# Weaving the middle feed-forward column groups and moving the next corner pass's Winograd sums into the woven group

A Trainium2 kernel in raw Bass, reviewed for correctness before it was run.

## The reference

~~~python
import math
import jax, jax.numpy as jnp
from jax import lax
import numpy as np
D_MODEL = 1024
BATCH = 1
SEQ = 512
DEPTH = 2
MEM_LEN = 256
N_EVEN = (DEPTH + 1) // 2
N_ODD = DEPTH // 2
MIX_WIDTH = D_MODEL
EPS = 1e-6
Q_BLOCK = 128
HGRN_DIM = 128
HGRN_WIDTH = MIX_WIDTH // 2
HGRN_HEADS = HGRN_WIDTH // HGRN_DIM
HGRN_CHUNK = 64
DIFF_WIDTH = MIX_WIDTH - HGRN_WIDTH
DIFF_HEADS = 4
DIFF_V_DIM = DIFF_WIDTH // DIFF_HEADS
DIFF_QK_DIM = DIFF_V_DIM // 2
FOX_WIDTH = MIX_WIDTH // 2
FOX_HEADS = 8
FOX_DIM = FOX_WIDTH // FOX_HEADS
CONV_CH = MIX_WIDTH - FOX_WIDTH
CONV_WIDTH = 31
XATTN_HEADS = 4
XATTN_DIM = D_MODEL // XATTN_HEADS
D_FF = 2816
EVEN_IN = 4 * HGRN_WIDTH + 3 * DIFF_WIDTH
EVEN_SPLITS = [HGRN_WIDTH, 2 * HGRN_WIDTH, 3 * HGRN_WIDTH, 4 * HGRN_WIDTH,
               4 * HGRN_WIDTH + DIFF_WIDTH, 4 * HGRN_WIDTH + 2 * DIFF_WIDTH]
ODD_IN = 3 * FOX_WIDTH + FOX_HEADS + 2 * CONV_CH
ODD_SPLITS = [FOX_WIDTH, 2 * FOX_WIDTH, 3 * FOX_WIDTH, 3 * FOX_WIDTH + FOX_HEADS,
              3 * FOX_WIDTH + FOX_HEADS + CONV_CH]
kernel_name = "hybrid_hgrn2_diffattn_fox_conformer_trunk"
def rms_norm(x, g):
    xf = x.astype(jnp.float32)
    y = xf * lax.rsqrt(jnp.mean(xf * xf, axis=-1, keepdims=True) + EPS)
    return (y * g.astype(jnp.float32)).astype(x.dtype)
def layer_norm(x, g, b):
    xf = x.astype(jnp.float32)
    mu = jnp.mean(xf, axis=-1, keepdims=True)
    var = jnp.mean(jnp.square(xf - mu), axis=-1, keepdims=True)
    y = (xf - mu) * lax.rsqrt(var + EPS) * g.astype(jnp.float32) + b.astype(jnp.float32)
    return y.astype(x.dtype)
def swiglu(x, w_gate, w_up, w_down):
    return (jax.nn.silu(x @ w_gate) * (x @ w_up)) @ w_down
def to_heads(t, n_heads):
    b, s, _ = t.shape
    return t.reshape(b, s, n_heads, -1).transpose(0, 2, 1, 3)
def from_heads(t):
    b, n, s, d = t.shape
    return t.transpose(0, 2, 1, 3).reshape(b, s, n * d)
def alibi_slopes(n):
    return jnp.asarray(2.0 ** (-8.0 * np.arange(1, n + 1) / n), jnp.float32)
def causal_block_attention(q, k, v, bias_fn):
    seq = q.shape[2]
    scale = q.shape[-1] ** -0.5
    outs = []
    for blk in range(seq // Q_BLOCK):
        q0, q1 = blk * Q_BLOCK, (blk + 1) * Q_BLOCK
        logits = jnp.einsum('bgtd,bgsd->bgts', q[:, :, q0:q1], k[:, :, :q1]).astype(jnp.float32) * scale
        logits = logits + bias_fn(q0, q1)
        t_pos = jnp.arange(q0, q1)[:, None]
        s_pos = jnp.arange(q1)[None, :]
        logits = jnp.where(s_pos <= t_pos, logits, -jnp.inf)
        p = jax.nn.softmax(logits, axis=-1).astype(v.dtype)
        outs.append(jnp.einsum('bgts,bgsv->bgtv', p, v[:, :, :q1]))
    return jnp.concatenate(outs, axis=2)
def hgrn2_mixer(q, f_logit, inp, gate, lb, norm_g):
    f32 = jnp.float32
    bsz, seq, _ = q.shape
    lbh = jnp.maximum(lb.astype(f32), 0.0).reshape(HGRN_HEADS, 1, HGRN_DIM)
    z = to_heads(f_logit.astype(f32), HGRN_HEADS)
    logf = jnp.logaddexp(jnp.log(lbh), jnp.log1p(-lbh) + jax.nn.log_sigmoid(z))
    k = -jnp.expm1(logf)
    qh = to_heads(q.astype(f32), HGRN_HEADS)
    vh = to_heads(inp.astype(f32), HGRN_HEADS)
    nc = seq // HGRN_CHUNK
    def chunks(t):
        return t.reshape(bsz, HGRN_HEADS, nc, HGRN_CHUNK, -1).transpose(2, 0, 1, 3, 4)
    causal = jnp.tril(jnp.ones((HGRN_CHUNK, HGRN_CHUNK), bool))[:, :, None]
    def step(state, xs):
        qc, kc, vc, lfc = xs
        b = jnp.cumsum(lfc, axis=-2)
        decay = jnp.exp(jnp.where(causal, b[..., :, None, :] - b[..., None, :, :], -jnp.inf))
        scores = jnp.einsum('bhtd,bhsd,bhtsd->bhts', qc, kc, decay)
        o = (jnp.einsum('bhts,bhsv->bhtv', scores, vc)
             + jnp.einsum('bhtd,bhdv->bhtv', qc * jnp.exp(b), state))
        b_end = b[..., -1:, :]
        state = (jnp.exp(b_end)[..., 0, :, None] * state
                 + jnp.einsum('bhsd,bhsv->bhdv', kc * jnp.exp(b_end - b), vc))
        return state, o
    s0 = jnp.zeros((bsz, HGRN_HEADS, HGRN_DIM, HGRN_DIM), f32)
    _, o = lax.scan(step, s0, (chunks(qh), chunks(k), chunks(vh), chunks(logf)))
    o = o.transpose(1, 0, 3, 2, 4).reshape(bsz, seq, HGRN_HEADS, HGRN_DIM)
    o = rms_norm(o, norm_g.reshape(HGRN_HEADS, HGRN_DIM))
    o = o.reshape(bsz, seq, HGRN_WIDTH) * jax.nn.silu(gate.astype(f32))
    return o.astype(q.dtype)
def diff_attention(q, k, v, lam_p, norm_g, layer_idx):
    f32 = jnp.float32
    bsz, seq, _ = q.shape
    def split_maps(t):
        return t.reshape(bsz, seq, 2 * DIFF_HEADS, DIFF_QK_DIM).transpose(0, 2, 1, 3)
    vh = jnp.repeat(to_heads(v, DIFF_HEADS), 2, axis=1)
    slopes = jnp.repeat(alibi_slopes(DIFF_HEADS), 2)
    def alibi(q0, q1):
        t_pos = jnp.arange(q0, q1, dtype=f32)[:, None]
        s_pos = jnp.arange(q1, dtype=f32)[None, :]
        return -slopes[None, :, None, None] * (t_pos - s_pos)
    o = causal_block_attention(split_maps(q), split_maps(k), vh, alibi)
    o = o.reshape(bsz, DIFF_HEADS, 2, seq, DIFF_V_DIM).astype(f32)
    lam_init = 0.8 - 0.6 * math.exp(-0.3 * layer_idx)
    lp = lam_p.astype(f32)
    lam = jnp.exp(jnp.sum(lp[0] * lp[1])) - jnp.exp(jnp.sum(lp[2] * lp[3])) + lam_init
    o = o[:, :, 0] - lam * o[:, :, 1]
    o = rms_norm(o.transpose(0, 2, 1, 3), norm_g.reshape(DIFF_HEADS, DIFF_V_DIM)) * (1.0 - lam_init)
    return o.reshape(bsz, seq, DIFF_WIDTH).astype(q.dtype)
def even_mixer(hn, w_in, w_out, lb, hgrn_g, lam_p, diff_g, layer_idx):
    proj = hn @ w_in
    a_q, a_f, a_i, a_g, b_q, b_k, b_v = jnp.split(proj, EVEN_SPLITS, axis=-1)
    ya = hgrn2_mixer(a_q, a_f, a_i, a_g, lb, hgrn_g)
    yb = diff_attention(b_q, b_k, b_v, lam_p, diff_g, layer_idx)
    return jnp.concatenate([ya, yb], axis=-1) @ w_out
def odd_mixer(hn, w_in, w_out, f_bias, conv_w, conv_b, ln_g, ln_b):
    f32 = jnp.float32
    proj = hn @ w_in
    c_q, c_k, c_v, c_f, d_a, d_g = jnp.split(proj, ODD_SPLITS, axis=-1)
    logf = jax.nn.log_sigmoid(c_f.astype(f32) + f_bias.astype(f32))
    cum_f = jnp.cumsum(logf, axis=1).transpose(0, 2, 1)
    def forget_bias(q0, q1):
        return cum_f[:, :, q0:q1, None] - cum_f[:, :, None, :q1]
    yc = from_heads(causal_block_attention(to_heads(c_q, FOX_HEADS), to_heads(c_k, FOX_HEADS),
                                           to_heads(c_v, FOX_HEADS), forget_bias))
    u = d_a * jax.nn.sigmoid(d_g)
    conv = lax.conv_general_dilated(u, conv_w[:, None, :].astype(u.dtype), window_strides=(1,),
                                    padding=[(CONV_WIDTH - 1, 0)],
                                    dimension_numbers=('NWC', 'WIO', 'NWC'),
                                    feature_group_count=CONV_CH) + conv_b.astype(u.dtype)
    yd = jax.nn.silu(layer_norm(conv, ln_g, ln_b))
    return jnp.concatenate([yc.astype(hn.dtype), yd.astype(hn.dtype)], axis=-1) @ w_out
def cross_attention(hn, mem, mem_g, w_q, w_kv, w_o):
    q = to_heads(hn @ w_q, XATTN_HEADS)
    k, v = jnp.split(rms_norm(mem, mem_g) @ w_kv, 2, axis=-1)
    kh, vh = to_heads(k, XATTN_HEADS), to_heads(v, XATTN_HEADS)
    logits = jnp.einsum('bhtd,bhsd->bhts', q, kh).astype(jnp.float32) * (XATTN_DIM ** -0.5)
    p = jax.nn.softmax(logits, axis=-1).astype(vh.dtype)
    return from_heads(jnp.einsum('bhts,bhsv->bhtv', p, vh)) @ w_o
def setup_inputs(seed: int = 0) -> dict:
    key = jax.random.key(seed)
    ks = jax.random.split(key, 32)
    f32 = jnp.float32
    def nrm(k, shape, scale):
        return scale * jax.random.normal(k, shape, f32)
    def gain(k, shape):
        return 1.0 + 0.02 * jax.random.normal(k, shape, f32)
    return {
        "x": nrm(ks[0], (BATCH, SEQ, D_MODEL), 1.0),
        "mem": nrm(ks[1], (BATCH, MEM_LEN, D_MODEL), 1.0),
        "ffn_norm_pre": gain(ks[2], (DEPTH, 2, D_MODEL)),
        "ffn_norm_post": gain(ks[3], (DEPTH, 2, D_MODEL)),
        "ffn_w_gate": nrm(ks[4], (DEPTH, 2, D_MODEL, D_FF), D_MODEL ** -0.5),
        "ffn_w_up": nrm(ks[5], (DEPTH, 2, D_MODEL, D_FF), D_MODEL ** -0.5),
        "ffn_w_down": nrm(ks[6], (DEPTH, 2, D_FF, D_MODEL), D_FF ** -0.5),
        "mix_norm_pre": gain(ks[7], (DEPTH, D_MODEL)),
        "mix_norm_post": gain(ks[8], (DEPTH, D_MODEL)),
        "even_w_in": nrm(ks[9], (N_EVEN, D_MODEL, EVEN_IN), D_MODEL ** -0.5),
        "even_w_out": nrm(ks[10], (N_EVEN, MIX_WIDTH, D_MODEL), MIX_WIDTH ** -0.5),
        "hgrn_lb_logits": nrm(ks[11], (N_EVEN, HGRN_WIDTH), 0.5),
        "hgrn_norm_g": gain(ks[12], (N_EVEN, HGRN_WIDTH)),
        "diff_lambda": nrm(ks[13], (N_EVEN, 4, DIFF_QK_DIM), 0.1),
        "diff_norm_g": gain(ks[14], (N_EVEN, DIFF_WIDTH)),
        "odd_w_in": nrm(ks[15], (N_ODD, D_MODEL, ODD_IN), D_MODEL ** -0.5),
        "odd_w_out": nrm(ks[16], (N_ODD, MIX_WIDTH, D_MODEL), MIX_WIDTH ** -0.5),
        "fox_f_bias": 2.0 + nrm(ks[17], (N_ODD, FOX_HEADS), 0.1),
        "conv_w": nrm(ks[18], (N_ODD, CONV_WIDTH, CONV_CH), CONV_WIDTH ** -0.5),
        "conv_b": nrm(ks[19], (N_ODD, CONV_CH), 0.02),
        "conv_ln_g": gain(ks[20], (N_ODD, CONV_CH)),
        "conv_ln_b": nrm(ks[21], (N_ODD, CONV_CH), 0.02),
        "xattn_norm_pre": gain(ks[22], (DEPTH, D_MODEL)),
        "xattn_norm_post": gain(ks[23], (DEPTH, D_MODEL)),
        "mem_norm_g": gain(ks[24], (DEPTH, D_MODEL)),
        "xattn_w_q": nrm(ks[25], (DEPTH, D_MODEL, D_MODEL), D_MODEL ** -0.5),
        "xattn_w_kv": nrm(ks[26], (DEPTH, D_MODEL, 2 * D_MODEL), D_MODEL ** -0.5),
        "xattn_w_o": nrm(ks[27], (DEPTH, D_MODEL, D_MODEL), D_MODEL ** -0.5),
    }
def reference(x, mem, ffn_norm_pre, ffn_norm_post, ffn_w_gate, ffn_w_up, ffn_w_down,
              mix_norm_pre, mix_norm_post,
              even_w_in, even_w_out, hgrn_lb_logits, hgrn_norm_g, diff_lambda, diff_norm_g,
              odd_w_in, odd_w_out, fox_f_bias, conv_w, conv_b, conv_ln_g, conv_ln_b,
              xattn_norm_pre, xattn_norm_post, mem_norm_g, xattn_w_q, xattn_w_kv, xattn_w_o):
    lb_all = jnp.cumsum(jax.nn.softmax(hgrn_lb_logits.astype(jnp.float32), axis=0), axis=0)
    lb_all = lb_all - lb_all[0]
    def half_ffn(h, l, j):
        y = swiglu(rms_norm(h, ffn_norm_pre[l, j]), ffn_w_gate[l, j], ffn_w_up[l, j], ffn_w_down[l, j])
        return h + 0.5 * rms_norm(y, ffn_norm_post[l, j])
    h = x
    for l in range(DEPTH):
        h = half_ffn(h, l, 0)
        hn = rms_norm(h, mix_norm_pre[l])
        if l % 2 == 0:
            e = l // 2
            y = even_mixer(hn, even_w_in[e], even_w_out[e], lb_all[e], hgrn_norm_g[e],
                           diff_lambda[e], diff_norm_g[e], l)
        else:
            o = l // 2
            y = odd_mixer(hn, odd_w_in[o], odd_w_out[o], fox_f_bias[o], conv_w[o], conv_b[o],
                          conv_ln_g[o], conv_ln_b[o])
        h = h + rms_norm(y, mix_norm_post[l])
        y = cross_attention(rms_norm(h, xattn_norm_pre[l]), mem, mem_norm_g[l],
                            xattn_w_q[l], xattn_w_kv[l], xattn_w_o[l])
        h = h + rms_norm(y, xattn_norm_post[l])
        h = half_ffn(h, l, 1)
    return h
_drawn_inputs = setup_inputs
def setup_inputs(seed=0):
    import zlib
    import numpy as np
    out = dict(_drawn_inputs(seed))
    spreads = {}
    factors = {'ffn_norm_post': 3.301,
     'mix_norm_post': 3.229,
     'hgrn_norm_g': 6.443,
     'diff_lambda': 5.752,
     'diff_norm_g': 4.855,
     'fox_f_bias': 64.0,
     'conv_b': 4.166,
     'conv_ln_g': 32.907,
     'conv_ln_b': 32.947,
     'xattn_norm_pre': 3.721,
     'xattn_norm_post': 3.747}
    for name, (base, spread) in spreads.items():
        noise = np.random.default_rng([zlib.crc32(name.encode()), seed]).standard_normal(out[name].shape)
        drawn = base * np.exp(spread * noise) if base else spread * noise
        out[name] = __import__('jax').numpy.asarray(drawn.astype(out[name].dtype))
    for name, factor in factors.items():
        out[name] = (out[name] * factor).astype(out[name].dtype)
    return out
~~~

## The kernel before

This version passed the check below.

Parts that the change does not touch are left out, as marked.

~~~python
import math
from collections import Counter
import numpy as np
import concourse.bass as bass
from concourse import mybir
D = 1024
SEQ = 512
MEM = 256
FF = 2816
DEPTH = 2
assert (DEPTH + 1) // 2 == 1
P = 128
KT = D // P
TT = SEQ // P
MT = MEM // P
EPS = 1e-6
KV_GROUPS = 2 * D // 256
GC = 512
PK = 2
RAW_SLOTS = 4
SPLIT_SLOTS = 4
LOOKAHEAD = 3
HEAD = 128
HALF = SEQ // 2
FOX_HEADS = 8
CONV_W = 31
CONV_T = 4
FF_GROUPS = ((0, 3), (3, 3), (6, 5))
QUADS = 3
N_FF = FF // 256
MID_SLOTS = QUADS
S1, S2, S3, S4, A12, A22, A11 = range(7)
WOVEN = (6, 7, 8, 9, 10)
WOVEN_UNITS = ("B11", "T1", "T2", "B21", "T3", "B22", "T4")
WOVEN_SUMS = ("T1", "T2", "T3", "T4")
WOVEN_CORNERS = ("B11", "B12", "B22", "B21")
WOVEN_BY_DMA = ("B11", "B21")
NEG = -1e30
FFN_PRE, MIX_PRE, X_PRE = 0, 32, 48
MEM_G, HGRN_G, DIFF_G, CONV_B, LN_G, LN_B, CONV_TAPS = 64, 80, 84, 88, 92, 96, 100
N_VEC = CONV_TAPS + CONV_W * CONV_T
def quad_units():
    early, late = range(QUADS - 1), QUADS - 1
    out = [(name, q) for name in ("T1", "B11", "B21") for q in early]
    out += [("B11", late), ("B21", late), ("T1", late)]
    return out + [(name, q) for name in ("T2", "B22", "T3", "T4") for q in range(QUADS)]
def quad_pieces():
    units = quad_units()
    corners, sums = units[:3 * QUADS], units[3 * QUADS:]
    return [part[n:n + 2] for part in (corners, sums) for n in range(0, len(part), 2)]
def piece_of(unit):
    return unit // 2 if unit < 3 * QUADS else (3 * QUADS + 1) // 2 + (unit - 3 * QUADS) // 2
def stages():
    out = []
    def ffn(l, j):
        for n, (_, ng) in enumerate(FF_GROUPS):
            out.append(("gate_up", l, (j, n), ng, KT // PK))
            if n < len(FF_GROUPS) - 1:
                out.append(("quads", l, (j, n), 1, len(quad_pieces())))
            else:
                out.append(("down", l, (j, n), 2, ng))
    for l in range(DEPTH):
        ffn(l, 0)
        out.append(("even_in", l, None, 7, 4) if l % 2 == 0 else ("odd_in", l, None, 6, 4))
        late = l % 2
        out.append(("kv", l, None, KV_GROUPS - late, 2))
        out.append(("mix_out", l, "late_kv" if late else None, 2, 4))
        out.append(("xq", l, None, 2, 4))
        out.append(("xo", l, None, 2, 4))
        ffn(l, 1)
    return out
EVEN_COLS = [("a_f", 512), ("a_q", 0), ("a_g", 1536), ("a_i", 1024), ("b_q", 2048), ("b_k", 2560), ("b_v", 3072)]
ODD_COLS = [("d_g", 2056), ("c_f", 1536), ("d_a", 1544), ("c_q", 0), ("c_k", 512), ("c_v", 1024)]
TOKEN_MAJOR = ("a_i", "b_v", "c_v")
LEVELS = [64, 32, 16, 8, 4, 2, 1]
CROSS = [(1, 0), (2, 1), (3, 2), (2, 0), (3, 1), (3, 0)]
CROSS_SLOT = [0, 2, 1, 3]
O_BANK = [6, 7, 4, 5]
def build(nc, A, out, h_kept, mem_kept):
    f32, f32r, bf16, i8 = mybir.dt.float32, mybir.dt.float32r, mybir.dt.bfloat16, mybir.dt.int8
    ALU, ACT, AX = mybir.AluOpType, mybir.ActivationFunctionType, mybir.AxisListType
    MUL, ADD, SUB = ALU.mult, ALU.add, ALU.subtract
    LAM_INIT = 0.8 - 0.6 * math.exp(-0.3 * 0)
    FLOAT = 4
    top = [(int(nc.sbuf_base) + 511) // 512 * 512]
    def place(name, shape, dt=f32, at=None, size=FLOAT):
        n = (int(np.prod(shape[1:])) * size + 31) // 32 * 32
        if at is None:
            at = top[0]
            top[0] += n
        assert at + n <= nc.sbuf_usable_end, (name, at + n - nc.sbuf_usable_end)
        return nc.alloc_sbuf_tensor_at(name, shape, dt, offset=at)
    NB = 4 * SEQ
# ... lines 94 to 156 left out
    MID = MID_SLOTS * 7 * HALF
# ... lines 158 to 184 left out
    UN = CONV_T * (U0 + SEQ)
# ... lines 186 to 210 left out
    PS = nc.alloc_psum_tensor("ps", [P, 8, 512], f32)
# ... lines 212 to 216 left out
    def sem(name):
        return nc.alloc_semaphore(name)
# ... lines 219 to 265 left out
    STAGES = stages()
    R21, R22, R11, R12 = range(4)
    S_HELD_IN = [R22, R11, R21, R12]
    S_MADE = [0, 2, 1, 3]
    S_HIGH_AT = [6, 7, 8, 9]
    low_part = lambda n: lo_aside[:, lo_by_dma[n][1]] if n in lo_by_dma and lo_by_dma[n][1] < 2 else wlo[:, n % SPLIT_SLOTS]
    s_low = lambda s: s_lo_early[:, s] if s < 3 else s_lo_last[:]
    SQUARES_AT = [5, 9, 13]
    SPREAD_AT = [1, 2, 3, 4, 6, 10, 14]
    SCALED_AT = [n + 2 for n in SPREAD_AT]
    HI_AT = [n + 1 for n in SCALED_AT[:4]]
    ADDED = 4
    TOKENS = [slice(0, HALF), slice(HALF, SEQ)]
    KV_PIECES = 2 * KV_GROUPS
    MEAN_AT = 14
    FOX_KV_AT = [0, 1, 2, 4, 5, 6, 8, 9, 10, 11, 12, 13, 14, 15]
    A_GROUPS = 4
# ... lines 283 to 288 left out
    def woven(kind, l, arg, g):
        return scaled_rows(kind, l, arg) and FF_GROUPS[arg[1]][0] + g in WOVEN
    def group_pieces(kind, g, n, arg=None, l=0):
        return len(WOVEN_UNITS) if woven(kind, l, arg, g) else 1 if kind == "odd_in" and ODD_COLS[g][0] == "c_f" else \
# ... lines 293 to 309 left out
    def post_scale(kind):
        return 2.0 if kind == "down" else 1.0
    def opens_scaled(n_stage):
        return n_stage + 1 < len(STAGES) and STAGES[n_stage + 1][0] == "gate_up"
    def opens(n_stage):
        return n_stage + 1 < len(STAGES)
    def tile(t):
        return slice(t * P, (t + 1) * P)
    def columns(g):
        return slice(g * GC, (g + 1) * GC)
    raw_of, raw_split, passes = [], [], []
    sum_at, lo_by_dma, woven_base, woven_group = {}, {}, [], {}
    for n_stage, (kind, l, arg, ng, n) in enumerate(STAGES):
        if kind != "quads":
            for g in range(ng):
# ... lines 325 to 337 left out
                for i, name in enumerate(WOVEN_BY_DMA):
                    lo_by_dma[unit[name]] = len(woven_base), i
                woven_group[n_stage, g] = len(woven_base)
                woven_base.append(base)
            continue
# ... lines 343 to 346 left out
    def woven_first_of(w):
        return w // len(WOVEN) * len(WOVEN)
    def await_lo(eng, n):
        if n in lo_by_dma:
# ... lines 351 to 355 left out
    def await_raw(eng, n):
        eng.wait_ge(raw_full[n % RAW_SLOTS], 32 * (n // RAW_SLOTS + 1))
    pass_of = {base: k for k, (base, _, _) in enumerate(passes)}
    units_at = {base + i: (k, units) for k, (base, _, _) in enumerate(passes) for i, units in enumerate(quad_pieces())}
    READS = ["P1", "P2", "P5", "P6", "P3a", "P3b", "P7a", "P7b", "P4a", "P4b"]
    COPIES = ["P1", "P5", "P6", "P4a", "P4b"]
    DONE = 13
# ... lines 363 to 377 left out
    SUMS = ["T1", "T2 early", "T3 early", "T4 early", "T2 late", "T3 late", "T4 late"]
    def sum_made(k, name, q):
        return len(SUMS) * k + 1 + SUMS.index(name if name == "T1" else name + (" late" if q == QUADS - 1 else " early"))
    def loaded_corners(k):
        return 16 * QUADS * (k + 1)
# ... lines 383 to 401 left out
    class Engine:
# ... lines 403 to 406 left out
        def run(self, ins, s=None, n=1):
            s = self.chain if s is None else s
            self.made[s.name] += n
            ins.then_inc(s, n)
# ... lines 411 to 427 left out
    def _(sp):
# ... lines 429 to 519 left out
        piece = ended = loads = 0
        for n_stage, (kind, l, arg, ng, np_) in enumerate(STAGES):
            first_piece = piece
            if kind == "gate_up":
                j, n = arg
                g0 = FF_GROUPS[n][0]
                after = piece + stage_pieces(kind, l, arg, ng, np_)
                for g in range(ng):
                    for kp in range(4):
# ... lines 529 to 539 left out
                        loads += 1
                        if piece and after in pass_of and g == (2 if n == 0 else 1) and kp < 3:
                            load_corners(pass_of[after], l, j, (kp,))
                        if scaled_rows(kind, l, arg) and n == 0 and (g, kp) == (1, 1):
                            keep_h()
                    if g == ng - 1 and not piece:
                        load_corners(0, l, j)
                piece = after
                continue
            if kind == "quads":
# ... lines 550 to 556 left out
            for g in range(ng):
                for n_piece in range(group_pieces(kind, g, np_, arg)):
                    late = arg == "late_kv" and g == 0
                    kp = (0, 1, 0, 1, 2, 3)[n_piece] if late else n_piece
                    if late and n_piece in (2, 3):
                        src = four_rows(A["xattn_w_kv"][l], 4 * kp, (KV_GROUPS - 1) * 256)
                    elif kind == "down":
# ... lines 564 to 580 left out
            if ends_sublayer(kind, arg):
# ... lines 582 to 587 left out
                ended += 1
                if opens_scaled(n_stage):
                    _, l_next, (j_next, _), _, _ = STAGES[n_stage + 1]
                    sp.dma_start(pre_gain[:], A["ffn_norm_pre"][l_next, j_next:j_next + 1].broadcast_to([P, D])).then_inc(pre_gain_loaded, 16)
        assert piece == total_pieces
# ... lines 593 to 598 left out
    def _(pool):
        E = Engine(pool, pool_step)
# ... lines 601 to 621 left out
        def make_tables():
# ... lines 623 to 648 left out
            E.run(g.tensor_copy(level_mask[:, len(LEVELS), :], ident[:]), tables_ready)
        for n_stage, (kind, l, arg, ng, np_) in enumerate(STAGES):
            base_piece = E.piece
            for n in range(base_piece, base_piece + stage_pieces(kind, l, arg, ng, np_)):
# ... lines 653 to 666 left out
            elif kind == "odd_in":
# ... lines 668 to 676 left out
                E.seen[ring_squared.name] += CONV_T
            elif ends_sublayer(kind, arg) and opens_scaled(n_stage):
                power(1, 0)
                input_power(0)
# ... lines 681 to 690 left out
    def _(act):
        E = Engine(act, scalar_step)
        a = nc.scalar.activation
        def split(n):
            slot = n % SPLIT_SLOTS
            if raw_of[n] is None:
                split_units(n, slot)
                return
# ... lines 699 to 707 left out
            gains = piece_gain[n]
            if gains is None:
                a(flat(whi[:, slot]), flat(raw[:, from_slot]), ACT.Copy).then_inc(hi_made, 1)
                return
# ... lines 712 to 760 left out
        def square_tile(kind, bank, t, done):
# ... lines 762 to 765 left out
            square_result(kind, bank, t, 1)
        def close_sublayer(kind, n, n_stage):
            first, second = 4 * (E.group % 2), 4 * ((E.group + 1) % 2)
            done = E.piece + SPLIT_SLOTS
# ... lines 770 to 779 left out
            def next_h(t):
                E.await_(h_ready)
                act.wait_ge(h_squared, E.made[h_squared.name])
                square_h(t, h_scratch[:])
            if not opens(n_stage):
                for t in range(TT):
                    square_tile(kind, second, t, done + n)
# ... lines 787 to 880 left out
        def attention(n_steps, n_blocks, o_copy, exponents, probsT, meanwhile=None, kv_layer=None, started=False,
# ... lines 882 to 884 left out
            for i in range(n_steps + 2):
# ... lines 886 to 905 left out
                if i >= TT + 2 and (i - TT - 2) % TT == 0 and (i - TT - 2) // TT < y_parts:
                    E.own()
                    input_hi((i - TT - 2) // TT)
                if meanwhile is not None:
                    meanwhile(i)
            if kv_layer is not None:
                E.piece += len(kv_at)
        r = 0
# ... lines 914 to 953 left out
        def sums_high(step):
# ... lines 955 to 962 left out
            E.run(a(s_hi[:, s], corner_sums[:, S_HELD_IN[s]], ACT.Copy), s_hi_ready)
        def weave(w, group, mids, held_mid):
            base, bank = woven_base[w], 4 * (group % 2)
            x_out, z_out = [PS[:, b, :].rearrange("p (f n) -> p f n", f=2) for b in (bank, bank + 2)]
# ... lines 967 to 970 left out
            split_next()
            if held_mid is not None:
                plain, g, held = held_mid
                if plain:
                    plain_high(g, held)
                else:
# ... lines 977 to 980 left out
            split_next()
            if held_mid is not None and not plain:
                sums_of_blocks_high(g, sums)
            keep(1, c22[:], z_out)
# ... lines 985 to 995 left out
        mids = sums = 0
        for n_stage, (kind, l, arg, ng, np_) in enumerate(STAGES):
            base_piece = E.piece
            early = from_h(kind, arg)
            if kind == "kv":
                continue
            if kind == "gate_up":
                held_mid = None
                for g in range(ng):
                    if woven(kind, l, arg, g):
                        mids += 1
                        weave(woven_group[n_stage, g], E.group + g, mids, held_mid)
                    else:
                        for kp in range(4):
# ... lines 1010 to 1015 left out
                        mids += 1
                    held_mid = None
                    if woven(kind, l, arg, g):
                        if g + 1 < ng and woven(kind, l, arg, g + 1):
                            held_mid = (arg[1] == len(FF_GROUPS) - 1, g, mids)
                            sums += arg[1] < len(FF_GROUPS) - 1
                            continue
# ... lines 1023 to 1044 left out
            if kind == "quads":
                k = pass_of[base_piece - 2]
                def copy(name):
                    if opening(k):
                        src, dst, done = product_at(k, name, E.group)
                        if done is None:
                            act.wait_ge(pieces_used, passes[k][0] + len(quad_pieces()) + SPLIT_SLOTS)
                        else:
# ... lines 1053 to 1070 left out
            for g in range(straight(kind, ng)):
                bank = 4 * (E.group % 2)
                if ends_sublayer(kind, arg) and g == 1:
                    close_sublayer(kind, np_, n_stage)
                    continue
                for kp in range(3 if arg == "late_kv" else 0, group_pieces(kind, g, np_, arg, l)):
# ... lines 1077 to 1236 left out
    def _(dve):
        E = Engine(dve, vector_step)
        v = nc.vector
        def split(n):
            slot = n % SPLIT_SLOTS
            if raw_of[n] is None:
                dve.wait_ge(hi_made, n + 1)
                k, units = units_at[n]
# ... lines 1245 to 1250 left out
            if n in lo_by_dma:
                return
            if gains is None:
                dve.wait_ge(hi_made, n + 1)
                v.tensor_tensor(flat(wlo[:, slot]), flat(raw[:, from_slot]), flat(whi[:, slot]).bitcast(f32),
# ... lines 1256 to 1297 left out
        def input_lo(k, src=None):
            E.await_(xhi_ready)
            E.run(v.tensor_tensor(xlo[:, k, :], y[:, k, :] if src is None else src, xhi[:, k, :].bitcast(f32), SUB),
                  xlo_ready)
        def open_lo(t, bank, bs=(0, 1)):
# ... lines 1303 to 1321 left out
        def reads_of(k, group):
            def read(name):
                src, dst, done = product_at(k, name, group)
                if done is None:
                    dve.wait_ge(pieces_used, passes[k][0] + len(quad_pieces()) + SPLIT_SLOTS)
                else:
# ... lines 1328 to 1333 left out
            return lambda name: None if opening(k) and name in COPIES else read(name)
        late = QUADS - 1
        def t1_sums(k):
            dve.wait_ge(w11_loaded, loaded_corners(k))
            dve.wait_ge(w12_loaded, loaded_corners(k))
            E.run(v.tensor_tensor(flat(w12[:]), flat(w12[:]), flat(w11[:]), SUB), combined)
        def t2_sums(k, q0, n):
            base, first_raw, _ = passes[k]
            at_raw = first_raw + q0 // 2
# ... lines 1343 to 1345 left out
            E.run(v.tensor_tensor(w12[:, q0:q0 + n, :], raw[:, at_raw % RAW_SLOTS, 0:n, :], w12[:, q0:q0 + n, :], SUB), combined)
        def t3_sums(k, q0, n):
            await_lo(dve, passes[k][0] + piece_of(quad_units().index(("B11", q0 + n - 1))))
            dve.wait_ge(combined, sum_made(k, "T2", q0))
            E.run(v.tensor_tensor(w11[:, q0:q0 + n, :], w12[:, q0:q0 + n, :], w11[:, q0:q0 + n, :], SUB), combined)
        def t4_sums(k, q0, n):
            await_lo(dve, passes[k][0] + piece_of(quad_units().index(("B21", q0 + n - 1))))
            E.run(v.tensor_tensor(w21[:, q0:q0 + n, :], w21[:, q0:q0 + n, :], w12[:, q0:q0 + n, :], SUB), combined)
        def quads(k):
            read = reads_of(k, E.group)
            def release():
                E.release_banks()
                E.group += 1
            t2_sums(k, late, 1)
            split_next()
            read("P1")
            split_next()
            read("P2")
            read("P5")
            t3_sums(k, late, 1)
            split_next()
            t4_sums(k, late, 1)
            split_next()
            read("P6")
# ... lines 1370 to 1383 left out
            release()
        def close_sublayer(kind, n, n_stage):
            first, second = 4 * (E.group % 2), 4 * ((E.group + 1) % 2)
            done = E.piece + SPLIT_SLOTS
# ... lines 1388 to 1423 left out
            def update(t, made, parts=1):
                dve.wait_ge(*made)
                if t == 0 and kind == "down" and scaled_rows("gate_up", *STAGES[n_stage][1:3]):
                    E.await_(h_back, 32)
                E.await_(rstd_ready)
# ... lines 1429 to 1454 left out
            if kind != "down":
                E.seen[tile_done.name] += TT - 1
            if not opens(n_stage):
                update(0, take(0))
                update(1, take(1))
# ... lines 1460 to 1465 left out
            def row_variance(t):
                E.await_(h_squared)
                E.run(v.tensor_scalar(var_in[:, t:t + 1], h_squares[:, t:t + 1], EPS, None, ADD), input_var_ready)
            if opens_scaled(n_stage):
                update(0, take(0))
                gain_rows(0)
# ... lines 1472 to 1535 left out
        def attention(n_steps, maximum, normalize, differential, meanwhile=None, with_kv=False, started=False,
                      kv_at=range(KV_PIECES), y_parts=0, recip_first=False):
            for i in range(2 if started else 0, n_steps + 1):
# ... lines 1539 to 1542 left out
                if i >= 1 and not recip_first:
                    normalize(i - 1)
                if meanwhile is not None:
                    meanwhile(i)
                for done in (0, 1) if started and i == 2 else (i - 1,):
# ... lines 1548 to 1617 left out
            v.tensor_tensor(plain_lo[:, 2 * g:2 * g + 2, :], paired(mid[:, 4:8, :]),
                            plain_hi[:, 2 * g:2 * g + 2, :].bitcast(f32), SUB).then_inc(mid_lo_ready, 2)
        def block_sums(mids):
            dve.wait_ge(product_ready, mids)
            a12, a22, a11, a21 = [mid[:, 4 + n, :] for n in range(4)]
            E.run(v.tensor_tensor(mid[:, S1, :], a21, a22, ADD))
            first_sum = E.last
            E.run(v.tensor_tensor(mid[:, S3, :], a11, a21, SUB))
            dve.wait_ge(*first_sum)
            E.run(v.tensor_tensor(mid[:, S2, :], mid[:, S1, :], a11, SUB))
            E.own()
            v.tensor_tensor(mid[:, S4, :], a12, mid[:, S2, :], SUB).then_inc(sums_ready, 1)
        def block_low(g, mids):
            dve.wait_ge(mid_hi_ready, 2 * mids - 1)
            v.tensor_tensor(mid_lo[:, g, 4:7, :], mid[:, 4:7, :], mid_hi[:, g, 4:7, :].bitcast(f32),
                            SUB).then_inc(mid_lo_ready, 1)
        def sums_of_blocks_low(g, mids):
            dve.wait_ge(mid_hi_ready, 2 * mids)
            v.tensor_tensor(mid_lo[:, g, 0:4, :], mid[:, 0:4, :], mid_hi[:, g, 0:4, :].bitcast(f32),
                            SUB).then_inc(mid_lo_ready, 1)
        def token_sums(step):
            def whole(r, k0, half):
                E.run(v.tensor_tensor(corner_sums[:, r], token_half(xhi, k0, half).bitcast(f32),
                                      token_half(xlo, k0, half).bitcast(f32), ADD))
            def combine(dst, x, y, op):
                E.own()
                E.run(v.tensor_tensor(corner_sums[:, dst], corner_sums[:, x], corner_sums[:, y], op), s_made)
            def low(s):
                E.await_(s_hi_ready)
                E.run(v.tensor_tensor(s_low(s), corner_sums[:, S_HELD_IN[s]], s_hi[:, s].bitcast(f32), SUB), s_lo_ready)
            if step == 4:
                whole(R21, 0, 1)
                whole(R22, 4, 1)
                combine(R22, R21, R22, ADD)
            if step == 5:
                whole(R11, 0, 0)
                combine(R21, R11, R21, SUB)
            if step == 6:
                dve.wait_ge(s_made, E.made[s_made.name])
                E.run(v.tensor_tensor(corner_sums[:, R11], corner_sums[:, R22], corner_sums[:, R11], SUB), s_made)
                whole(R12, 4, 0)
            if step == 7:
                combine(R12, R12, R11, SUB)
            if 7 <= step <= 10:
                low(S_MADE[step - 7])
        def weave(w, group, mids, held_mid):
            base, bank = woven_base[w], 4 * (group % 2)
            x_out, y_out, z_out = [PS[:, bank + b, :].rearrange("p (f n) -> p f n", f=2) for b in range(3)]
            u12 = halves_of(mid[:, 4:8, :], 0)
            c21 = halves_of(mid[:, 4:8, :], 1)
            def unit_done(name):
                dve.wait_ge(pieces_used, base + WOVEN_UNITS.index(name) + 1 + SPLIT_SLOTS)
            if held_mid is not None:
                plain, g, held = held_mid
                if not plain:
                    block_sums(held)
            split_next()
            if held_mid is not None:
                if plain:
                    plain_low(g, held)
                else:
                    block_low(g, held)
            split_next()
            if held_mid is not None and not plain:
                sums_of_blocks_low(g, held)
            split_next()
            split_next()
            dve.wait_ge(product_kept, 3 * w + 1)
            unit_done("B21")
            v.tensor_tensor(c11[:], y_out, c11[:], ADD).then_inc(c11_ready, 1)
            split_next()
            dve.wait_ge(product_kept, 3 * w + 2)
            unit_done("T3")
            v.tensor_tensor(c22[:], x_out, c22[:], ADD).then_inc(c22_ready, 1)
            split_next()
            dve.wait_ge(product_kept, 3 * w + 3)
            unit_done("B22")
            E.run(v.tensor_tensor(c12[:], z_out, c12[:], ADD))
            E.own()
            if mids > 1:
                dve.wait_ge(mid_lo_ready, 2 * (mids - 1))
            dve.wait_ge(c11_silu, w + 1)
            v.tensor_tensor(u12, c11[:], c12[:], MUL)
            split_next()
            dve.wait_ge(gate_silu, mids).then_inc(bank_free[bank // 4], 1)
            dve.wait_ge(c22_ready, w + 1)
            v.tensor_tensor(c21, c21, c22[:], MUL).then_inc(product_ready, 1)
        mids = 0
        for n_stage, (kind, l, arg, ng, np_) in enumerate(STAGES):
            base_piece = E.piece
            stats = from_h(kind, arg)
            other = 4 * ((E.group + 1) % 2)
            rows = scaled_rows(kind, l, arg)
            if kind == "gate_up":
                after = base_piece + stage_pieces(kind, l, arg, ng, np_)
                held_mid = None
                for g in range(ng):
                    bank = 4 * (E.group % 2)
                    plain = arg[1] == len(FF_GROUPS) - 1
                    if woven(kind, l, arg, g):
                        mids += 1
                        weave(woven_group[n_stage, g], E.group, mids, held_mid)
                    for kp in range(0 if woven(kind, l, arg, g) else 4):
                        if stats and g == 0 and kp == 0:
                            E.piece += 1
                        else:
                            split_next()
                        if rows and arg[1] == 0:
                            token_sums(4 * g + kp)
                        if g == ng - 1 and after in pass_of:
                            k = pass_of[after]
                            if kp == 0:
                                t1_sums(k)
                            if kp == 1:
                                t2_sums(k, 0, late)
                            if kp == 2:
                                t3_sums(k, 0, late)
                            if kp == 3:
                                t4_sums(k, 0, late)
                        if base_piece == 0 and (g, kp) == (0, 1):
                            copy_rest(other + 2)
                            split_rstd()
                        if stats and not rows and (g, kp) == (0, 2):
                            input_spread(other)
                        if base_piece == 0 and (g, kp) == (1, 0):
                            memory_scale()
                        if base_piece == 0 and (g, kp) == (1, 3):
                            memory_copy(0)
                    if base_piece == 0 and g == 0:
                        memory_variance()
                    held_mid = None
                    if woven(kind, l, arg, g):
                        E.group += 1
                        if g + 1 < ng and woven(kind, l, arg, g + 1):
                            held_mid = (plain, g, mids)
                            continue
                        if plain:
                            plain_low(g, mids)
                        else:
                            block_sums(mids)
                            block_low(g, mids)
                            if g == ng - 1:
                                split_next()
                            sums_of_blocks_low(g, mids)
                        continue
                    E.group_done()
                    mids += 1
                    if mids > 1:
                        dve.wait_ge(mid_lo_ready, 2 * (mids - 1))
                    if rows:
                        dve.wait_ge(gate_silu, mids)
                        v.tensor_tensor(paired(mid[:, 4:8, :]), paired(mid[:, 4:8, :]), PS[:, bank + 2:bank + 4, :],
                                        MUL).then_inc(product_ready, 1)
                        dve.wait_ge(product_ready, mids).then_inc(bank_free[bank // 4], 1)
                    else:
                        rows_scale = rsb[:].unsqueeze(1).broadcast_to([P, 2, SEQ])
                        v.tensor_tensor(paired(mid[:, 4:8, :]), PS[:, bank:bank + 2, :], rows_scale,
                                        MUL).then_inc(gate_scaled, 1)
                        v.tensor_tensor(paired(mid[:, 0:4, :]), PS[:, bank + 2:bank + 4, :], rows_scale,
                                        MUL).then_inc(up_scaled, 1)
                        dve.wait_ge(up_scaled, mids).then_inc(bank_free[bank // 4], 1)
                        dve.wait_ge(gate_silu, mids)
                        v.tensor_tensor(mid[:, 4:8, :], mid[:, 4:8, :], mid[:, 0:4, :], MUL).then_inc(product_ready, 1)
                    if g == ng - 1 and not plain:
                        split_next()
                    E.group += 1
                    if plain:
                        plain_low(g, mids)
                        continue
                    block_sums(mids)
                    block_low(g, mids)
                    if g == ng - 1:
                        split_next()
                    sums_of_blocks_low(g, mids)
                E.last = (mid_lo_ready, 2 * mids)
                continue
            if kind == "quads":
                quads(pass_of[base_piece - 2])
                continue
            if kind == "kv":
# ... lines 1798 to 1800 left out
            for g in range(straight(kind, ng)):
                bank = 4 * (E.group % 2)
                name = column_name(kind, g)
                if ends_sublayer(kind, arg) and g == 1:
                    close_sublayer(kind, np_, n_stage)
                    continue
                for kp in range(3 if arg == "late_kv" else 0, group_pieces(kind, g, np_, arg, l)):
# ... lines 1808 to 1876 left out
                else:
                    E.group_done()
                    dst = {"a_f": a_b, "a_q": a_q, "a_g": a_g, "d_g": sg, "c_q": c_q, "c_k": c_k}.get(name)
                    dst = dst[:] if dst is not None else u[:, :, U0:] if name == "d_a" else \
                        x_q[l % 2][:, 4 * g:4 * g + 4, :]
                    scale = {"c_q": 0.125}.get(name, 0.0625 if kind == "xq" else None)
                    rows_scale = rsb[:].unsqueeze(1).broadcast_to([P, 4, SEQ]) if name != "d_a" else sg[:]
                    if scale is None:
                        E.run(v.tensor_tensor(dst, PS[:, bank:bank + 4, :], rows_scale, MUL), proj_ready)
                    elif kind == "xq" and g == 1:
# ... lines 1887 to 1903 left out
            if kind == "even_in":
# ... lines 1905 to 1927 left out
                def level_sub(n):
                    L = LEVELS[n]
# ... lines 1930 to 1937 left out
                def level_mul(n):
                    L = LEVELS[n]
# ... lines 1940 to 2023 left out
            if kind == "odd_in":
# ... lines 2025 to 2035 left out
                input_lo(3)
                assert next(conv_left, None) is None
                for c in range(1, CONV_T):
                    dve.wait_ge(ring_squared, KT + c + 1)
# ... lines 2040 to 2077 left out
    def _(pe):
        E = Engine(pe, None)
# ... lines 2080 to 2115 left out
        def input_spread(bank):
            E.await_(rstd_in_split)
            for t in range(TT):
                for part in (rstd_in_hi, rstd_in_lo):
                    last = mm(PS[:, bank, t * P:(t + 1) * P], part[:, t:t + 1].broadcast_to([P, P]), ident_r[:],
                              start=part is rstd_in_hi, stop=part is rstd_in_lo)
            E.run(last, spread_ready)
        def column_sums(bank, c0, tile, start, stop):
# ... lines 2124 to 2294 left out
        def attention(n_steps, scores, blocks, pv, buffers=fox_probs, meanwhile=None, kv_layer=None, kv_started=False,
# ... lines 2296 to 2299 left out
            for i in range(n_steps):
# ... lines 2301 to 2308 left out
                if i + 2 < n_steps:
                    scores(i + 2)
                if meanwhile is not None:
                    meanwhile(i)
                if kv_layer is not None and i in kv_at and (i > 0 or not kv_started):
                    kv_piece(kv_layer, E.piece, kv_at.index(i))
                pe.wait_ge(probsT_copied, c0 + i + 1)
                n_banks = 1 if kv_layer is not None else 2
                if i >= n_banks:
                    pe.wait_ge(o_copied, o0 + i + 1 - n_banks)
                E.run(pv(i, PS[:, 6 + i % n_banks, :]), o_ready)
            if kv_layer is not None:
                E.piece += len(kv_at)
                E.await_(kv_copied)
# ... lines 2323 to 2346 left out
        def forget_gates(slot, bank):
# ... lines 2348 to 2351 left out
            return last
        def weave(w, bank):
            base, x, y, z = woven_base[w], bank, bank + 1, bank + 2
            if E.made["s_used"] == 0 or w == woven_first_of(w):
# ... lines 2356 to 2384 left out
        T = nc.tensor.transpose
# ... lines 2386 to 2405 left out
        mids, ended = 0, False
        for n_stage, (kind, l, arg, ng, np_) in enumerate(STAGES):
            stats = from_h(kind, arg)
            if kind == "kv":
# ... lines 2410 to 2415 left out
            if kind == "gate_up":
# ... lines 2417 to 2426 left out
                for q in range(ng):
# ... lines 2428 to 2435 left out
                    elif woven(kind, l, arg, q):
                        weave(woven_group[n_stage, q], 4 * (E.group % 2))
                        E.piece += len(WOVEN_UNITS)
                        E.group += 1
# ... lines 2440 to 2444 left out
            if kind == "quads":
                quads(pass_of[E.piece], mid_number(l, arg[0], FF_GROUPS[arg[1]][0]))
                continue
            if kind == "down":
                m0 = mid_number(l, arg[0], FF_GROUPS[arg[1]][0])
            for g in range(straight(kind, ng)):
# ... lines 2451 to 2460 left out
                if ends_sublayer(kind, arg) and g == 1:
                    if arg == "late_kv":
                        E.await_(kv_copied)
                    if kind == "down":
                        last_group(bank, n_kp, plain_hi, plain_lo,
                                   lambda kp: pe.wait_ge(mid_lo_ready, 2 * (m0 + kp + 1)), opens(n_stage), opens_scaled(n_stage))
                    else:
                        last_group(bank, n_kp, xhi, xlo, lambda kp: pe.wait_ge(xlo_ready, x_ready + 2 * kp + 2),
                                   opens(n_stage), opens_scaled(n_stage))
                    ended = True
                    continue
                if kind == "mix_out" and l % 2 == 1 and g == 0:
                    E.await_(conv_centred, CONV_T)
                late = arg == "late_kv" and g == 0
                for n_piece in range(n_kp):
                    kp = (0, 1, 0, 1, 2, 3)[n_piece] if late else n_piece
                    if late and n_piece in (2, 3):
                        if n_piece == 2:
                            spread(other + 2)
# ... lines 2480 to 2704 left out
INPUTS = ["x", "mem", "ffn_norm_pre", "ffn_norm_post", "ffn_w_gate", "ffn_w_up", "ffn_w_down",
# ... lines 2706 to 2708 left out
def kernel(**inputs):
# ... lines 2710 to 2713 left out
    for name in INPUTS:
        a = np.ascontiguousarray(inputs[name])
        arrays[name + "_dram"] = a
        tensors[name] = nc.dram_tensor(name + "_dram", a.shape, mybir.dt.from_np(a.dtype), kind="ExternalInput").ap()
    out = nc.dram_tensor("out_dram", (1, SEQ, D), mybir.dt.float32, kind="ExternalOutput").ap()
    h_kept = nc.dram_tensor("h_kept", (SEQ, D), mybir.dt.float32).ap()
    mem_kept = nc.dram_tensor("mem_kept", (D, MEM), mybir.dt.float32).ap()
# ... lines 2721 to 2724 left out
~~~

## The change

The change extends the seven-product Winograd form of the gate and up projections from the last five column groups to the last eight, so the middle stage of each scaled feed-forward uses it as well. That stage is followed by a "quads" pass, whose in-place weight sums T1 to T4 the Vector engine used to make between the four pieces of the last plain group. `weave` now takes `next_pass` and makes those sums between its own splits. One more `split_next()` after the last woven group keeps the look-ahead that the quads stage expects.

~~~diff
--- before.py
+++ after.py
@@ -29,9 +29,9 @@
 QUADS = 3
 N_FF = FF // 256
 MID_SLOTS = QUADS
 S1, S2, S3, S4, A12, A22, A11 = range(7)
-WOVEN = (6, 7, 8, 9, 10)
+WOVEN = (3, 4, 5, 6, 7, 8, 9, 10)
 WOVEN_UNITS = ("B11", "T1", "T2", "B21", "T3", "B22", "T4")
 WOVEN_SUMS = ("T1", "T2", "T3", "T4")
 WOVEN_CORNERS = ("B11", "B12", "B22", "B21")
 WOVEN_BY_DMA = ("B11", "B21")
@@ -1659,9 +1659,9 @@
             if step == 7:
                 combine(R12, R12, R11, SUB)
             if 7 <= step <= 10:
                 low(S_MADE[step - 7])
-        def weave(w, group, mids, held_mid):
+        def weave(w, group, mids, held_mid, next_pass):
             base, bank = woven_base[w], 4 * (group % 2)
             x_out, y_out, z_out = [PS[:, bank + b, :].rearrange("p (f n) -> p f n", f=2) for b in range(3)]
             u12 = halves_of(mid[:, 4:8, :], 0)
             c21 = halves_of(mid[:, 4:8, :], 1)
@@ -1676,13 +1676,19 @@
                 if plain:
                     plain_low(g, held)
                 else:
                     block_low(g, held)
+            if next_pass is not None:
+                t1_sums(next_pass)
             split_next()
             if held_mid is not None and not plain:
                 sums_of_blocks_low(g, held)
             split_next()
-            split_next()
+            if next_pass is not None:
+                t2_sums(next_pass, 0, late)
+            split_next()
+            if next_pass is not None:
+                t3_sums(next_pass, 0, late)
             dve.wait_ge(product_kept, 3 * w + 1)
             unit_done("B21")
             v.tensor_tensor(c11[:], y_out, c11[:], ADD).then_inc(c11_ready, 1)
             split_next()
@@ -1698,8 +1704,10 @@
                 dve.wait_ge(mid_lo_ready, 2 * (mids - 1))
             dve.wait_ge(c11_silu, w + 1)
             v.tensor_tensor(u12, c11[:], c12[:], MUL)
             split_next()
+            if next_pass is not None:
+                t4_sums(next_pass, 0, late)
             dve.wait_ge(gate_silu, mids).then_inc(bank_free[bank // 4], 1)
             dve.wait_ge(c22_ready, w + 1)
             v.tensor_tensor(c21, c21, c22[:], MUL).then_inc(product_ready, 1)
         mids = 0
@@ -1715,9 +1723,9 @@
                     bank = 4 * (E.group % 2)
                     plain = arg[1] == len(FF_GROUPS) - 1
                     if woven(kind, l, arg, g):
                         mids += 1
-                        weave(woven_group[n_stage, g], E.group, mids, held_mid)
+                        weave(woven_group[n_stage, g], E.group, mids, held_mid, pass_of.get(after) if g == ng - 1 else None)
                     for kp in range(0 if woven(kind, l, arg, g) else 4):
                         if stats and g == 0 and kp == 0:
                             E.piece += 1
                         else:
@@ -1746,8 +1754,10 @@
                     if base_piece == 0 and g == 0:
                         memory_variance()
                     held_mid = None
                     if woven(kind, l, arg, g):
+                        if g == ng - 1 and not plain:
+                            split_next()
                         E.group += 1
                         if g + 1 < ng and woven(kind, l, arg, g + 1):
                             held_mid = (plain, g, mids)
                             continue
~~~

## The check

The check is the build for the chip, then a run in the instruction-level simulator with its race detector on. The run must end, and the outputs must be finite and agree with the reference within bounds. The ways it can end:

A. it passes
B. a data race: two accesses to the same memory (SBUF, PSUM or DRAM) that nothing orders, a PSUM bank conflict among them
C. a semaphore race: a wait that different increments can meet, or an increment or clear that is not ordered with a wait and can change what the wait sees
D. deadlock or hang: instructions wait on each other for ever, whether the build finds the cycle, the simulator stops, or the run times out
E. NaN or inf turns up in an output or on the way
F. wrong values: finite, but they differ from the reference by more than the check allows
G. a read of memory that was never written or still holds another tile's data, or an access out of bounds
H. the build refuses the kernel: no space, an operand or instruction that the hardware rules do not allow, or a check of the builder such as low-precision accumulation
I. the chip stops the program with an error

## The review, before the run

The highest risk is the Vector engine's position in the piece stream when it makes the next pass's sums. These sums overwrite the corner buffers in place, so each has to follow the split of the unit it destroys.

**Look-ahead.** `LOOKAHEAD = 3`, and the old placement confirms it. With four pieces from `base`, the split at kp splits `base+kp+3`.
- kp=0 splits `base+3`, then T1 is made.
- kp=1 splits quads piece 0 (T1 of quads 0 and 1), then T2 overwrites `w12`.
- kp=2 splits piece 1 (B11 of quads 0 and 1), then T3 overwrites `w11`.
- kp=3 splits piece 2 (B21 of quads 0 and 1), then T4 overwrites `w21`.

T2, T3 and T4 each came directly after the split it depends on.

**New placement.** A woven group has seven pieces, so the quads pass starts at `base+7`. The seven `split_next()` calls split `base+3` to `base+9`. Quads pieces 0, 1 and 2 are therefore split by calls 5, 6 and 7.
- `t1_sums` stands after call 1 and before call 5: safe.
- `t2_sums(next_pass, 0, late)` stands after call 3, which split `base+5`. T1 of quads 0 and 1 is still unsplit in `w12`; call 5 would split it.
- `t3_sums(next_pass, 0, late)` stands after call 4, which split `base+6`. B11 of quads 0 and 1 is split by call 6.
- `t4_sums` stands after call 7: safe.

**Consequence.** `t3_sums` opens with `await_lo(dve, passes[k][0] + piece_of(quad_units().index(("B11", q0 + n - 1))))`. With q0=0 and n=2 this is the low part of quads piece 1.

For pieces with `raw_of[n] is None`, the low part appears to come from the Vector engine's own `split`, which waits on `hi_made` and subtracts. That split is two calls further down the same in-order queue. The engine would wait for an increment it has yet to issue.

`t2_sums` unpacks `base`, which no shown line uses, so its hidden lines probably hold the matching wait on the T1 piece. If so, the stop comes there. Once the Vector engine stops, no further low parts, `c11_ready` or `product_ready` arrive. Tensor, Scalar and DMA work then stop behind it.

If the hidden code has no such wait, T2 overwrites T1 before ACT or the Vector engine has read it. That would be a race or wrong products. Neither reading leaves the result right.

**Where first.** The fault needs `scaled_rows`, stage n=1 and g=2. The opening feed-forward appears to be unscaled, so the first hit would be its second feed-forward in layer 0.

**Checked and found sound or plausible**
- Split counts: seven in `weave`, the new one after it, and the existing one after `block_low`. That is nine, which agrees with `pass_of[base_piece - 2]` on the Vector engine.
- `pass_of.get(after)` gives None for the last feed-forward stage, which is followed by "down". `next_pass` is set only at `g == ng - 1`.
- Corner loads: SP still calls `load_corners` at g=1 for kp 0 to 2, ahead of `t1_sums`.
- Token sums: `token_sums` runs in stage n=0 (`arg[1] == 0`), so they exist before group 3 needs them.
- `woven_first_of` divides by `len(WOVEN)`, so it follows the change from five to eight.
- Held mids: `u12` and `c21` are written after `mid_lo_ready >= 2*(mids-1)`, and both held low parts increment it earlier.
- ACT already carries `held_mid` and `sums` for stages that are not plain. Its extra splits for a last woven group are in hidden lines, which leaves a small chance of a build error.
- Aliasing of `c11`, `c12`, `c22` and `lo_aside` with the corner buffers cannot be seen. This is a secondary race risk, since these buffers are now live between two quads passes.
- Numerics: the same product form is already in use for groups 6 to 10.

The place that deserves the least trust is the pair `t2_sums`/`t3_sums` after calls 3 and 4 in the Vector engine's `weave`; they belong after calls 5 and 6.

A 4%, B 7%, C 1%, D 76%, E 1%, F 6%, G 1%, H 4%, I 0%

Forecast: D.

## The result

The version deadlocked.

~~~text
DeadlockException: Deadlock detected!
simulate(): machine quiescent with 6 timeline(s) still parked — deadlock:
  core 0 I-15667: parked on SemWait { wait: SyncWait { sync_type: semaphore, id: 128, ant_name: Some("c22_ready"), wait_mode: sem_ge_imm, wait_value: Some(3), wait_reg: None }, receive_overhead_ns: 12 }
  core 0 I-1600: parked on SemWait { wait: SyncWait { sync_type: semaphore, id: 116, ant_name: Some("negated"), wait_mode: sem_ge_imm, wait_value: Some(7), wait_reg: None }, receive_overhead_ns: 8 }
  core 0 I-3157: parked on SemWait { wait: SyncWait { sync_type: semaphore, id: 126, ant_name: Some("c11_ready"), wait_mode: sem_ge_imm, wait_value: Some(3), wait_reg: None }, receive_overhead_ns: 8 }
  core 0 I-3159: parked on DeviceAcquire { device: Engine { engine: Activation, component: WAIT_STAGE }, role: OTHER, parts: DeviceParts { mask: 65535, mode: 0 } }
  core 0 I-6979: parked on SemWait { wait: SyncWait { sync_type: semaphore, id: 112, ant_name: Some("lo_made"), wait_mode: sem_ge_imm, wait_value: Some(187), wait_reg: None }, receive_overhead_ns: 11 }
  core 0 I-706: parked on SemWait { wait: SyncWait { sync_type: semaphore, id: 112, ant_name: Some("lo_made"), wait_mode: sem_ge_imm, wait_value: Some(186), wait_reg: None }, receive_overhead_ns: 0 }
  Core 0: DVE waits for an instruction of its own.
  Core 0: DVE is stuck at I-6979 (EventSemaphore, just before kernel.py:1346): lo_made (Sem112) is 185 and must be >= 187. DVE I-6982 (TensorTensor, kernel.py:1255) would add 1, but comes 2 instructions after this wait, on the same engine; 275 more instructions would add to it.
  Core 0: PL is stuck at I-1600 (DMACopy, kernel.py:618): negated (Sem116) is 6 and must be >= 7. ACT I-3217 (Activation, kernel.py:723) would add 1, but comes 36 instructions after I-3157, where ACT is stuck; 41 more instructions would add to it.
  Core 0: ACT is stuck at I-3157 (Activation, kernel.py:990): c11_ready (Sem126) is 2 and must be >= 3. DVE I-6988 (TensorTensor, kernel.py:1693) would add 1, but comes 6 instructions after I-6979, where DVE is stuck; 21 more instructions would add to it.
  Core 0: SP is stuck at I-706 (DMACopy, kernel.py:453): lo_made (Sem112) is 185 and must be >= 186. DVE I-6982 (TensorTensor, kernel.py:1255) would add 1, but comes 2 instructions after I-6979, where DVE is stuck; 275 more instructions would add to it.
[cut]
~~~

## The repair

A later version passed the same check. Against the failing version:

~~~diff
--- before.py
+++ after.py
@@ -1677,31 +1677,31 @@
                     plain_low(g, held)
                 else:
                     block_low(g, held)
             if next_pass is not None:
                 t1_sums(next_pass)
             split_next()
             if held_mid is not None and not plain:
                 sums_of_blocks_low(g, held)
             split_next()
-            if next_pass is not None:
-                t2_sums(next_pass, 0, late)
-            split_next()
-            if next_pass is not None:
-                t3_sums(next_pass, 0, late)
+            split_next()
             dve.wait_ge(product_kept, 3 * w + 1)
             unit_done("B21")
             v.tensor_tensor(c11[:], y_out, c11[:], ADD).then_inc(c11_ready, 1)
             split_next()
+            if next_pass is not None:
+                t2_sums(next_pass, 0, late)
             dve.wait_ge(product_kept, 3 * w + 2)
             unit_done("T3")
             v.tensor_tensor(c22[:], x_out, c22[:], ADD).then_inc(c22_ready, 1)
             split_next()
+            if next_pass is not None:
+                t3_sums(next_pass, 0, late)
             dve.wait_ge(product_kept, 3 * w + 3)
             unit_done("B22")
             E.run(v.tensor_tensor(c12[:], z_out, c12[:], ADD))
             E.own()
             if mids > 1:
                 dve.wait_ge(mid_lo_ready, 2 * (mids - 1))
             dve.wait_ge(c11_silu, w + 1)
             v.tensor_tensor(u12, c11[:], c12[:], MUL)
             split_next()
~~~

## Which parts matter

Each of these was run through the same check:

- only the part of the repair at lines 1686 to 1690 (from `if next_pass is not None:`) of the failing version: deadlocked, as before
- only the part of the repair at lines 1695 to 1695 (from `dve.wait_ge(product_kept, 3 * w + 2)`) of the failing version: deadlocked, as before
- only the part of the repair at lines 1699 to 1699 (from `dve.wait_ge(product_kept, 3 * w + 3)`) of the failing version: deadlocked, as before
- the repair without its part at lines 1686 to 1690 (from `if next_pass is not None:`) of the failing version: deadlocked, as before
- the repair without its part at lines 1695 to 1695 (from `dve.wait_ge(product_kept, 3 * w + 2)`) of the failing version: deadlocked, as before
- the repair without its part at lines 1699 to 1699 (from `dve.wait_ge(product_kept, 3 * w + 3)`) of the failing version: deadlocked, as before

## Why

The Vector engine's `weave` makes sums of the next quads pass too early. A woven group has seven pieces from `base`, and the quads pass starts at `base+7`. With `LOOKAHEAD = 3`, the i-th `split_next()` in `weave` splits `base+2+i`. Calls 5, 6 and 7 therefore split quads pieces 0, 1 and 2, which hold T1, B11 and B21 of quads 0 and 1.

The change puts `t2_sums(next_pass, 0, late)` between calls 3 and 4. T2 overwrites `w12`, where T1 is held, so it must first see T1 split. Its wait is in lines left out, but the tool places it: "I-6979 (EventSemaphore, just before kernel.py:1346): lo_made (Sem112) is 185 and must be >= 187". Line 1346 is the subtraction in `t2_sums`.

The numbers fit. After call 3 the low parts reach `base+5`, and `lo_made` stands at 185. Call 4 splits `base+6` and gives 186. Call 5 splits `base+7`, the T1 piece, and gives 187.

In code order the waiter, I-6979, comes first. I-6982 (line 1255), which is call 4's split, comes two instructions later, and call 5's split comes later still. The waiter needs increments that stand behind it in its own queue: "DVE waits for an instruction of its own."

The trip can be counted. ACT waits for `c11_ready` 3 and finds 2, so two weaves had reached their `c11_ready` increment. Groups 3, 4 and 5 are w = 0, 1, 2. The third is `g == ng - 1`, where `next_pass` is first set.

The other engines that the report names are followers:
- ACT waits for I-6988 (line 1693), which is behind the stuck wait.
- SP waits for `lo_made` 186.
- Pool waits for `negated` 7, which ACT would add.

`t3_sums` after call 4 has the same shape. It asks for piece 1, which call 6 splits. The run stopped before reaching it.

The repair leaves calls 3 and 4 adjacent (lines 1686 to 1690), puts T2 after call 5 (line 1695) and T3 after call 6 (line 1699). Every wait stays, and each now follows its increment in the queue. This cures the fault and does not silence the check.

The part runs show that all three parts are needed:
- Without the first part, the early T2 remains and stops as before. The same holds when only the second or only the third part is applied.
- Without the second part, no early T2 is made. `combined` stays at 7k+1, while `t3_sums` waits for 7k+2.
- Without the third part, T1, T2 early, T4 early and T2 late make 7k+4. The late `t3_sums` waits for `sum_made(k, "T2", q0)`, which is 7k+5, so the Vector engine stops there at the latest; a hidden wait in the split of the late T2 unit may stop it sooner.
- With only the first part, both sums are missing and `combined` falls further short.

The places of all these stops are reckoned from the code, because the part runs give only the verdict.

The wider `WOVEN`, the places of `t1_sums` and `t4_sums`, and the added `split_next()` stay in the version that passed and did not have to change.

Not settled: the wording of T2's wait, which engine holds I-15667 (the report is cut), and whether T3's early place alone would hang with T2 moved (not run).

## On a chip

The fault would do harm on a chip: the next increments that the wait needs stand behind it on the same engine, so the kernel would hang and time out. This rests on the code, on the PSUM page of the Trainium skill, which says the VectorE queue is strict FIFO, and on its page on debugging hangs, which lists unsatisfiable semaphore waits as a cause. No run on a chip is shown.

## The review in hindsight

The forecast was right, for the right reason. The deciding step was the call table: "The seven `split_next()` calls split `base+3` to `base+9`. Quads pieces 0, 1 and 2 are therefore split by calls 5, 6 and 7." Setting that against T2 after call 3 and T3 after call 4 gave a wait ahead of its own increment. The review's cure, "they belong after calls 5 and 6", is the repair that passed.

One limit is that it rested first on `t3_sums`, whose `await_lo` is visible, and gave T2's wait as probable. The run stopped at T2. The review said the stop would come there if that wait existed, and the lines holding it were left out, so no more could be read.

## What to carry to other kernels

When in-place work is moved between the steps of a look-ahead pipeline, write down which piece each step handles and which piece each moved operation waits for. If the number of steps in the group changes, old offsets from its start no longer fit work that has to follow the split of a piece beyond the group; count those from the end of the group. In a strict FIFO queue, a wait whose increments come from the same engine must stand after them, and when such work is moved, the removal and every re-insertion belong together.
